# Splitting the first upcoming weight tile of `front` and of `step4` at the end of the previous step, with the buffers and semaphore start values that this needs

A Trainium2 kernel in raw Bass, reviewed for correctness before it was run.

## The reference

~~~python
import jax, jax.numpy as jnp
from jax import lax
import numpy as np
D_MODEL = 1024
BATCH = 1
SEQ = 1024
DEPTH = 1
D_MIX = D_MODEL
D_HGRN = D_MIX // 2
D_CONV = D_MIX - D_HGRN
HGRN_HEAD_DIM = 128
HGRN_HEADS = D_HGRN // HGRN_HEAD_DIM
CHUNK = 64
CONV_WIDTH = 31
CONV_PAD = CONV_WIDTH // 2
N_IN = 5 * D_HGRN + 2 * D_CONV
PEER_HEADS = 8
PEER_KEYS = 128
PEER_EXPERTS = PEER_KEYS * PEER_KEYS
PEER_TOPK = 16
PEER_DKEY = 256
PEER_HALF = PEER_DKEY // 2
PEER_BLOCK = 128
EPS = 1e-6
kernel_name = 'hgrn2_conformer_peer_hybrid_encoder'
def _rmsnorm(x, g):
    xf = x.astype(jnp.float32)
    y = xf * lax.rsqrt(jnp.mean(xf * xf, axis=-1, keepdims=True) + EPS)
    return (y * g.astype(jnp.float32)).astype(x.dtype)
def _modulate(h, shift, scale):
    return h * (1 + scale[:, None, :]) + shift[:, None, :]
def _chunk_recurrence(q, k, v, logf):
    nb, nh, L, dk = q.shape
    dv = v.shape[-1]
    nc = L // CHUNK
    q = q.reshape(nb, nh, nc, CHUNK, dk)
    k = k.reshape(nb, nh, nc, CHUNK, dk)
    logf = logf.reshape(nb, nh, nc, CHUNK, dk)
    v = v.reshape(nb, nh, nc, CHUNK, dv)
    b = jnp.cumsum(logf, axis=3)
    b_ref = b[:, :, :, CHUNK // 2 - 1:CHUNK // 2, :]
    b_last = b[:, :, :, -1:, :]
    qr = q * jnp.exp(b - b_ref)
    kr = k * jnp.exp(b_ref - b)
    scores = jnp.einsum('bhntd,bhnsd->bhnts', qr, kr)
    incl = jnp.tril(jnp.ones((CHUNK, CHUNK), dtype=bool))
    scores = jnp.where(incl, scores, 0.0)
    o_intra = jnp.einsum('bhnts,bhnsv->bhntv', scores, v)
    u = jnp.einsum('bhnsd,bhnsv->bhndv', k * jnp.exp(b_last - b), v)
    a = jnp.exp(b_last[:, :, :, 0, :])
    def step(S, inp):
        a_n, u_n = inp
        return a_n[..., None] * S + u_n, S
    S0 = jnp.zeros((nb, nh, dk, dv), jnp.float32)
    _, S_prev = lax.scan(step, S0, (jnp.moveaxis(a, 2, 0), jnp.moveaxis(u, 2, 0)))
    S_prev = jnp.moveaxis(S_prev, 0, 2)
    o_inter = jnp.einsum('bhntd,bhndv->bhntv', q * jnp.exp(b), S_prev)
    return (o_intra + o_inter).reshape(nb, nh, L, dv)
def _hgrn2(q_raw, ff_raw, fb_raw, i_raw, g_raw, lb_fwd, lb_bwd, norm_g):
    nb, L, _ = q_raw.shape
    f32 = jnp.float32
    def heads(t):
        return t.astype(f32).reshape(nb, L, HGRN_HEADS, HGRN_HEAD_DIM).transpose(0, 2, 1, 3)
    q = jax.nn.silu(heads(q_raw))
    v = heads(i_raw)
    def gates(f_raw, lb):
        z = heads(f_raw)
        lbh = lb.astype(f32).reshape(1, HGRN_HEADS, 1, HGRN_HEAD_DIM)
        logf = jnp.log(lbh + (1 - lbh) * jax.nn.sigmoid(z))
        k = (1 - lbh) * jax.nn.sigmoid(-z)
        return k, logf
    k_f, logf_f = gates(ff_raw, lb_fwd)
    k_b, logf_b = gates(fb_raw, lb_bwd)
    o_f = _chunk_recurrence(q, k_f, v, logf_f)
    flip = lambda t: jnp.flip(t, axis=2)
    o_b = flip(_chunk_recurrence(flip(q), flip(k_b), flip(v), flip(logf_b)))
    o = (o_f + o_b).transpose(0, 2, 1, 3)
    o = o * lax.rsqrt(jnp.mean(o * o, axis=-1, keepdims=True) + EPS)
    o = o * norm_g.astype(f32).reshape(HGRN_HEADS, HGRN_HEAD_DIM)
    o = o.reshape(nb, L, D_HGRN) * jax.nn.silu(g_raw.astype(f32))
    return o.astype(q_raw.dtype)
def _conv_module(a, gate, w, bias, ln_g, ln_b):
    h = a * jax.nn.sigmoid(gate)
    h = lax.conv_general_dilated(
        h, w[:, None, :].astype(h.dtype), window_strides=(1,),
        padding=[(CONV_PAD, CONV_PAD)], dimension_numbers=('NWC', 'WIO', 'NWC'),
        feature_group_count=D_CONV) + bias
    hf = h.astype(jnp.float32)
    mu = jnp.mean(hf, axis=-1, keepdims=True)
    var = jnp.mean(jnp.square(hf - mu), axis=-1, keepdims=True)
    hf = (hf - mu) * lax.rsqrt(var + EPS) * ln_g.astype(jnp.float32) + ln_b.astype(jnp.float32)
    return jax.nn.silu(hf).astype(a.dtype)
def _peer(h, wq, keys1, keys2, u_tab, v_tab):
    nb, L, D = h.shape
    q = (h @ wq).reshape(nb, L, PEER_HEADS, PEER_DKEY)
    q1, q2 = q[..., :PEER_HALF], q[..., PEER_HALF:]
    s1 = jnp.einsum('blhd,kd->blhk', q1, keys1).astype(jnp.float32)
    s2 = jnp.einsum('blhd,kd->blhk', q2, keys2).astype(jnp.float32)
    v1, i1 = lax.top_k(s1, PEER_TOPK)
    v2, i2 = lax.top_k(s2, PEER_TOPK)
    cand = (v1[..., :, None] + v2[..., None, :]).reshape(nb, L, PEER_HEADS, PEER_TOPK * PEER_TOPK)
    sc, ci = lax.top_k(cand, PEER_TOPK)
    e = (jnp.take_along_axis(i1, ci // PEER_TOPK, axis=-1) * PEER_KEYS
         + jnp.take_along_axis(i2, ci % PEER_TOPK, axis=-1))
    w = jax.nn.softmax(sc, axis=-1)
    T = nb * L
    nsel = PEER_HEADS * PEER_TOPK
    hb = h.reshape(T // PEER_BLOCK, PEER_BLOCK, D)
    eb = e.reshape(T // PEER_BLOCK, PEER_BLOCK, nsel)
    wb = w.reshape(T // PEER_BLOCK, PEER_BLOCK, nsel)
    def block(args):
        hx, ex, wx = args
        u_sel = u_tab[ex]
        act = jax.nn.gelu(jnp.einsum('td,tjd->tj', hx, u_sel).astype(jnp.float32), approximate=False)
        coef = (wx * act).astype(hx.dtype)
        return jnp.einsum('tj,tjd->td', coef, v_tab[ex])
    y = lax.map(block, (hb, eb, wb))
    return y.reshape(nb, L, D)
def setup_inputs(seed: int = 0) -> dict:
    key = jax.random.key(seed)
    ks = jax.random.split(key, 24)
    nrm = jax.random.normal
    f32 = jnp.float32
    Dm = D_MODEL
    return {
        'x': nrm(ks[0], (BATCH, SEQ, Dm), f32),
        'c': nrm(ks[1], (BATCH, Dm), f32),
        'ada_w': nrm(ks[2], (DEPTH, Dm, 6 * Dm), f32) * (0.5 * Dm ** -0.5),
        'ada_b': nrm(ks[3], (DEPTH, 6 * Dm), f32) * 0.02,
        'norm_mix_g': 1.0 + 0.05 * nrm(ks[4], (DEPTH, Dm), f32),
        'w_in': nrm(ks[5], (DEPTH, Dm, N_IN), f32) * Dm ** -0.5,
        'lb_gamma_fwd': 0.1 * nrm(ks[6], (DEPTH + 1, D_HGRN), f32),
        'lb_gamma_bwd': 0.1 * nrm(ks[7], (DEPTH + 1, D_HGRN), f32),
        'hgrn_norm_g': 1.0 + 0.05 * nrm(ks[8], (DEPTH, D_HGRN), f32),
        'conv_w': nrm(ks[9], (DEPTH, CONV_WIDTH, D_CONV), f32) * CONV_WIDTH ** -0.5,
        'conv_b': 0.02 * nrm(ks[10], (DEPTH, D_CONV), f32),
        'conv_ln_g': 1.0 + 0.05 * nrm(ks[11], (DEPTH, D_CONV), f32),
        'conv_ln_b': 0.02 * nrm(ks[12], (DEPTH, D_CONV), f32),
        'w_out': nrm(ks[13], (DEPTH, D_MIX, Dm), f32) * D_MIX ** -0.5,
        'norm_ffn_g': 1.0 + 0.05 * nrm(ks[14], (DEPTH, Dm), f32),
        'peer_wq': nrm(ks[15], (DEPTH, Dm, PEER_HEADS * PEER_DKEY), f32) * Dm ** -0.5,
        'peer_keys1': nrm(ks[16], (DEPTH, PEER_KEYS, PEER_HALF), f32) * PEER_HALF ** -0.5,
        'peer_keys2': nrm(ks[17], (DEPTH, PEER_KEYS, PEER_HALF), f32) * PEER_HALF ** -0.5,
        'peer_u': nrm(ks[18], (DEPTH, PEER_EXPERTS, Dm), f32) * Dm ** -0.5,
        'peer_v': nrm(ks[19], (DEPTH, PEER_EXPERTS, Dm), f32),
        'final_ada_w': nrm(ks[20], (Dm, 2 * Dm), f32) * (0.5 * Dm ** -0.5),
        'final_ada_b': 0.02 * nrm(ks[21], (2 * Dm,), f32),
        'final_norm_g': 1.0 + 0.05 * nrm(ks[22], (Dm,), f32),
    }
def reference(x, c, ada_w, ada_b, norm_mix_g, w_in, lb_gamma_fwd, lb_gamma_bwd, hgrn_norm_g,
              conv_w, conv_b, conv_ln_g, conv_ln_b, w_out, norm_ffn_g, peer_wq, peer_keys1,
              peer_keys2, peer_u, peer_v, final_ada_w, final_ada_b, final_norm_g):
    c_act = jax.nn.silu(c)
    lb_fwd_all = jnp.cumsum(jax.nn.softmax(lb_gamma_fwd.astype(jnp.float32), axis=0), axis=0)
    lb_bwd_all = jnp.cumsum(jax.nn.softmax(lb_gamma_bwd.astype(jnp.float32), axis=0), axis=0)
    splits = [D_HGRN, 2 * D_HGRN, 3 * D_HGRN, 4 * D_HGRN, 5 * D_HGRN, 5 * D_HGRN + D_CONV]
    h = x
    for l in range(DEPTH):
        mod = c_act @ ada_w[l] + ada_b[l]
        sh1, sc1, g1, sh2, sc2, g2 = jnp.split(mod, 6, axis=-1)
        hn = _modulate(_rmsnorm(h, norm_mix_g[l]), sh1, sc1)
        proj = hn @ w_in[l]
        q_r, ff_r, fb_r, i_r, g_r, c_a, c_g = jnp.split(proj, splits, axis=-1)
        o_h = _hgrn2(q_r, ff_r, fb_r, i_r, g_r, lb_fwd_all[l], lb_bwd_all[l], hgrn_norm_g[l])
        o_c = _conv_module(c_a, c_g, conv_w[l], conv_b[l], conv_ln_g[l], conv_ln_b[l])
        mix = jnp.concatenate([o_h, o_c], axis=-1) @ w_out[l]
        h = h + g1[:, None, :] * mix
        hn2 = _modulate(_rmsnorm(h, norm_ffn_g[l]), sh2, sc2)
        ffn = _peer(hn2, peer_wq[l], peer_keys1[l], peer_keys2[l], peer_u[l], peer_v[l])
        h = h + g2[:, None, :] * ffn
    fsh, fsc = jnp.split(c_act @ final_ada_w + final_ada_b, 2, axis=-1)
    return _modulate(_rmsnorm(h, final_norm_g), fsh, fsc)
_drawn_inputs = setup_inputs
def setup_inputs(seed=0):
    import zlib
    import numpy as np
    out = dict(_drawn_inputs(seed))
    spreads = {}
    factors = {'norm_mix_g': 2.798,
     'lb_gamma_fwd': 8.0,
     'lb_gamma_bwd': 8.0,
     'hgrn_norm_g': 3.813,
     'conv_b': 16.163,
     'conv_ln_g': 11.946,
     'conv_ln_b': 29.683,
     'norm_ffn_g': 3.073}
    for name, (base, spread) in spreads.items():
        noise = np.random.default_rng([zlib.crc32(name.encode()), seed]).standard_normal(out[name].shape)
        drawn = base * np.exp(spread * noise) if base else spread * noise
        out[name] = __import__('jax').numpy.asarray(drawn.astype(out[name].dtype))
    for name, factor in factors.items():
        out[name] = (out[name] * factor).astype(out[name].dtype)
    return out
~~~

## The kernel before

This version passed the check below.

Parts that the change does not touch are left out, as marked.

~~~python
from contextlib import ExitStack
import numpy as np
import concourse.bass as bass
from concourse import mybir
F32 = mybir.dt.float32
BF16 = mybir.dt.bfloat16
F32R = mybir.dt.float32r
U32 = mybir.dt.uint32
I32 = mybir.dt.int32
ALU = mybir.AluOpType
ACT = mybir.ActivationFunctionType
AX = mybir.AxisListType
P = 128
T = 1024
D = 1024
DC = D // P
HALF = 512
HEADS = 4
CHUNK = 64
NCH = T // CHUNK
CONV_W = 31
PAD = CONV_W // 2
CONV_C = 4
DCONV = CONV_C * P
PROJ_HEAD = 5
TILES = [("sig", 0), ("glu", 0), ("sig", 1), ("glu", 1), ("ff", 0), ("fb", 0), ("sig", 2), ("glu", 2),
# ... lines 27 to 29 left out
NT = len(TILES)
ADA_AT = 2
EARLY_TAPS = 7
PE_TAPS = 6
SPLIT_AT = {(0, 11): 4, (0, 22): 5, (1, 1): 6, (1, 8): 7, (1, 17): 8, (1, 27): 9, (2, 4): 10, (2, 13): 11, (2, 23): 12,
            (3, 6): 14, (3, 10): 15}
BY_DVE = range(4, 16)
PH = 8
KEYS = 128
TOPK = 16
NB = T // P
WT = 32
EPS = 1e-6
LOWEST = -3.0e38
COL = {}
# ... lines 45 to 50 left out
NCOL = _at
KB = 1024
BASE = 16512
# ... lines 54 to 56 left out
CB = 7 * KB
# ... lines 58 to 63 left out
def by_half(ap):
    return ap.rearrange("p v (h c) -> p v h c", h=2)
def of_halves(ps):
    return ps[:, 0:HALF].rearrange("p (c v h r) -> p v h c r", c=DC // 2, v=2, h=2)[:, :, :, :, 0]
def constants(nc, m, io, sem):
    dma = sem("cols_in")
    with nc.Block() as block:
        @block.sync
        def _(sp):
            sp.dma_start(m.cols[:, :], io["cols"]).then_inc(dma, 16)
            sp.dma_start(m.keysT[:, :, :], io["keysT"]).then_inc(dma, 16)
            sp.wait_ge(dma, 32)
        @block.gpsimd
# ... lines 77 to 96 left out
def step1(nc, m, io, sem):
# ... lines 98 to 107 left out
    with ctx:
        m.hold = ExitStack()
        ps = m.ps = [m.hold.enter_context(nc.psum_tensor(f"s1_ps{v}", [P, T], F32)) for v in range(2)]
        ps_row = ctx.enter_context(nc.psum_tensor("s1_row", [P, HALF], F32))
        ps_mod = ctx.enter_context(nc.psum_tensor("s1_mod", [P, HALF], F32))
        ps_ss = ctx.enter_context(nc.psum_tensor("s1_ss", [P, T], F32))
        x_in = [sem(f"s1_x_in{k}") for k in range(DC)]
        ada_in = [sem(f"s1_ada_in{k}") for k in range(4)]
        cact_done, sq_ready, sq_used = sem("s1_cact"), sem("s1_sq_r"), sem("s1_sq_u")
        zeroed, row_ready, row_taken = sem("s1_zeroed"), sem("s1_row_r"), sem("s1_row_t")
        ss_ready, inv_ready, r_ready, mod_ready = sem("s1_ss"), sem("s1_inv"), sem("s1_r_s"), sem("s1_mod_r")
        y_ready, hi_ready, lbe, lbx = sem("s1_y_r"), sem("s1_hi"), sem("s1_lbe"), sem("s1_lbx")
        lo_ready, w_split = sem("s1_lo"), sem("s1_w_s")
        w_in, w_rounded = [sem(f"s1_w_in{s}") for s in range(2)], sem("s1_w_r")
        ahead = sem("s1_ahead")
        m.front_raw = raw_weights(m, "s2w", R0 + 112 * KB)
        block = ctx.enter_context(nc.Block())
        @block.sync
        def _(sp):
            for k in range(DC):
                sp.dma_start(x[:, k, :], io["xT"][k]).then_inc(x_in[k], 16)
            for n in range(4):
                v, ks = n % 2, slice(n // 2 * 4, n // 2 * 4 + 4)
                sp.dma_start(ada[:, v, ks, :], io["ada"][v][:, ks, :]).then_inc(ada_in[n], 16)
            sp.wait_ge(sq_used, DC)
            for n in range(2):
                sp.dma_start(raw[:, n, :], io["w_in"][n].rearrange("p k m -> p (k m)")).then_inc(w_in[n], 16)
            sp.wait_ge(row_ready, 1)
            for s in range(2):
                sp.dma_start(m.front_raw[s][:, :, :], io["w_in"][2 + s]).then_inc(ahead, 16)
            sp.wait_ge(ahead, 32)
        @block.scalar
        def _(act):
# ... lines 141 to 147 left out
            act.activation(lbt[:, 4:8, :], lbt[:, 0:4, :], ACT.Exp).then_inc(lbe, 1)
            act.wait_ge(inv_ready, 1)
            act.activation(r[:, :], r[:, :], ACT.Sqrt).then_inc(r_ready, 1)
            act.wait_ge(row_ready, 1)
            act.activation(rows[:, :], ps_row[:, :], ACT.Copy).then_inc(row_taken, 1)
            for n in range(2):
                act.wait_ge(w_in[n], 16)
                act.activation(m.w_hi[n][:, :, :].rearrange("p k m -> p (k m)"), raw[:, n, :], ACT.Copy)\
                    .then_inc(w_rounded, 1)
            for k in range(DC):
                act.wait_ge(y_ready, k + 1)
                act.activation(m.hn_hi[:, :, k, :], two(x[:, k, :]), ACT.Copy).then_inc(hi_ready, 1)
        @block.gpsimd
        def _(pool):
            for n in range(2):
                pool.wait_ge(w_rounded, n + 1)
                flat = [x[n][:, :, :].rearrange("p k m -> p (k m)") for x in (m.w_lo, m.w_hi)]
                pool.tensor_tensor(flat[0], raw[:, n, :], flat[1].bitcast(F32), ALU.subtract).then_inc(w_split, 1)
        @block.tensor
        def _(pe):
            for k in range(DC):
                pe.wait_ge(sq_ready, k + 1)
                for h in range(2):
                    mm = pe.matmul(ps_ss[:, h * HALF:(h + 1) * HALF], m.ones[:, :],
                                   sq[:, k % 2, h * HALF:(h + 1) * HALF], start=(k == 0), stop=(k == DC - 1))
                mm.then_inc(sq_used, 1)
            mm2 = pe.drain()
            mm2.then_inc(ss_ready, 1)
            pe.wait_ge(cact_done, 1)
            pe.wait_ge(zeroed, 1)
            for k in range(DC):
# ... lines 179 to 192 left out
            for k in range(DC):
                pe.wait_ge(lo_ready, k + 1)
                for s in range(2):
                    project(pe, ps[s], m.w_hi[s], m.w_lo[s], m.hn_hi, m.hn_lo, (k,))
            pe.drain()
        @block.vector
        def _(dve):
# ... lines 200 to 204 left out
            for d in range(2):
                for l in range(2):
                    dve.tensor_tensor(lbt[:, 2 * d + l, :], gam[:, d, l, :], lbt[:, 4 + d, :], ALU.subtract)
            dve.drain().then_inc(lbx, 1)
            dve.wait_ge(ss_ready, 1)
# ... lines 210 to 230 left out
            dve.drain()
            def remainder(k):
                dve.wait_ge(hi_ready, k + 1)
                dve.tensor_tensor(m.hn_lo[:, :, k, :], two(x[:, k, :]), m.hn_hi[:, :, k, :].bitcast(F32), ALU.subtract)\
# ... lines 235 to 244 left out
class Weights:
# ... lines 246 to 255 left out
    def load(self, sp, pair, s, src):
        sp.wait_ge(self.split, pair * 2 + s + 1)
        sp.dma_start(self.raw[s][:, :, :], src).then_inc(self.arrived[s], 16)
    def round(self, act, pair, s):
        act.wait_ge(self.arrived[s], pair * 16 + 16)
        act.wait_ge(self.used, pair * 2 + s + 1)
        act.activation(self.hi[s][:, :, :], self.raw[s][:, :, :], ACT.Copy).then_inc(self.rounded, 1)
    def remainder(self, pool, pair, s):
        pool.wait_ge(self.rounded, pair * 2 + s + 1)
        pool.tensor_tensor(self.lo[s][:, :, :], self.raw[s][:, :, :], self.hi[s][:, :, :].bitcast(F32),
                           ALU.subtract).then_inc(self.split, 1)
    def ready(self, pe, pair, s):
        pe.wait_ge(self.split, pair * 2 + s + 3)
def project(pe, out, w_hi, w_lo, x_hi, x_lo, ks=range(DC), halves=range(2), first=0, last=DC - 1):
    for k in ks:
        for h in halves:
# ... lines 272 to 299 left out
def front(nc, m, io, sem):
    at, col = m.at, m.col
    hd = m.head
    W = 4 * KB
# ... lines 304 to 327 left out
    with ctx:
        w = Weights(m, sem, "s2w", m.front_raw)
        ps = m.ps
        po = ctx.enter_context(nc.psum_tensor("s2_po", [P, T], F32))
        pv = ctx.enter_context(nc.psum_tensor("s2_pv", [P, T], F32))
# ... lines 333 to 356 left out
        mix_in = [sem(f"s3_mix_in{i}") for i in range(2 * HEADS - 1)]
        next_in = sem("s3_next_in")
        root, done, stored = sem("s3_root"), sem("s3_done"), sem("s3_stored")
        sums_ready, sums_taken = sem("s3_sums"), sem("s3_sums_t")
        block = ctx.enter_context(nc.Block())
        def allowed(quad, d):
            t0 = quad // 2 * CHUNK + (quad % 2 * 32 if d == 0 else 0)
            t1 = quad // 2 * CHUNK + (CHUNK if d == 0 else quad % 2 * 32 + 32)
            return slice(32 * quad, 32 * quad + 32), t0, t1
        def place(part, d, odd, i):
            first = odd if d == 0 else 1 - odd
            n = 4 * part + 2 * i + first
            return n, (NCH - 1 - n if d else n)
        def row_items(k):
            return [(v, v, k) for v in range(6)]
        FROM_DRAM = [HEADS + c for c in range(CONV_C)] + list(range(HEADS - 1))
        raw = [at(f"s3_mix{i}", [P, T], F32, f[n]) for i, n in enumerate((0, 1, 2, 3, 4, 5, 9))]
        next_w = m.next_w = [at(f"s3_next_w{i}", [P, DC, P], F32, f[12 + i]) for i in range(2)]
        next_x = m.next_x = at("s3_next_x", [P, 2, T], F32, f[10])
        split_dve = sem("s2_split_dve")
        def wait_split(engine, n):
            if n in BY_DVE:
                engine.wait_ge(split_dve, n - BY_DVE.start + 1)
            else:
                engine.wait_ge(w.split, n + 3 - (len(BY_DVE) if n >= BY_DVE.stop else 0))
        def tile_of(kind, h):
            return TILES.index((kind, h))
        @block.sync
        def _(sp):
            for n in range(2, NT):
                k = n - ADA_AT
                if 0 <= k < DC:
                    if k:
                        sp.wait_ge(ada_used, k)
                    for s in range(6):
                        sp.dma_start(ada[:, s, :], io["ada"][2 + s][:, k, :]).then_inc(ada_in[s], 16)
                src = io["w_in"][n + 2] if n + 2 < NT else io["w_out"][n + 2 - NT]
                wait_split(sp, n)
                sp.dma_start(w.raw[n % 2][:, :, :], src).then_inc(w.arrived[n % 2], 16)
            sp.wait_ge(conv_stored, 16 * CONV_C)
            for b in range(2):
                sp.wait_ge(pm_ready[b], 8 * (HEADS - 1) + 4)
                sp.wait_ge(qe_ready[b], HEADS)
            for i, k in enumerate(FROM_DRAM):
                if k < HEADS:
                    sp.wait_ge(stored, 16 * (k + 1))
                sp.dma_start(raw[i][:, :], m.mix[k]).then_inc(mix_in[i], 16)
            sp.wait_ge(o_ready, HEADS)
            for i in range(2):
                sp.dma_start(next_x[:, i, :], io["xT"][i]).then_inc(next_in, 16)
                sp.dma_start(next_w[i][:, :, :], io["w_out"][2 + i]).then_inc(next_in, 16)
            sp.wait_ge(next_in, 64)
        @block.gpsimd
        def _(pool):
            for n in range(2, 4):
                w.remainder(pool, n // 2, n % 2)
            pool.memset(hd.reset[:, :], 1.0)
            pool.drain()
            pool.memset(hd.reset[:, 0::CHUNK], 0.0)
            pool.drain().then_inc(reset_ready, 1)
            for n in range(16, 20):
                w.remainder(pool, n // 2, n % 2)
            pool.wait_ge(conv_done, CONV_C)
            for d in range(2):
                pool.memset(st[d][:, :, :], 0.0)
            pool.drain().then_inc(st_zero, 1)
            pool.wait_ge(conv_stored, 16 * CONV_C)
            for d in range(2):
                pool.memset(state[d][:, 0, :], 0.0)
            pool.drain().then_inc(state_zero, 1)
            for n in range(20, NT + 2):
                w.remainder(pool, n // 2, n % 2)
            for i, k in enumerate(FROM_DRAM):
                if i % 2 == 0:
                    pool.wait_ge(mix_hi, i + 1)
                    pool.tensor_tensor(m.hn_lo[:, :, k, :], two(raw[i][:, :]), m.hn_hi[:, :, k, :].bitcast(F32),
                                       ALU.subtract).then_inc(lo_pool, 1)
        @block.tensor
        def _(pe):
            def project_part(n, ks):
                if 0 in ks:
                    wait_split(pe, n)
                    if n == 2:
                        pe.wait_ge(evac, 1)
                    elif n == 3:
                        pe.wait_ge(glu_done, 1)
                    else:
                        pe.wait_ge(evac, n - 2)
                mm = project(pe, ps[n % 2], w.hi[n % 2], w.lo[n % 2], m.hn_hi, m.hn_lo, ks)
                if DC - 1 in ks:
                    mm.then_inc(w.used, 1)
            def project_tiles(*tiles):
                for kind, h in tiles:
                    project_part(tile_of(kind, h), range(DC))
            def ada_rows(k):
                for s in range(6):
                    pe.wait_ge(ada_in[s], 16 * (k + 1))
                for h in range(2):
                    for v in range(4):
                        pe.matmul(po[32 * v:32 * v + 1, h * HALF:(h + 1) * HALF], m.cact[:, k:k + 1],
                                  ada[:, v, h * HALF:(h + 1) * HALF], start=(k == 0), stop=(k == DC - 1))
# ... lines 458 to 542 left out
                pe.wait_ge(diag_made, 1)
                pe.wait_ge(mod_taken, 1)
                pe.wait_ge(glu_done, CONV_C)
                for k in range(PE_TAPS):
                    for h in range(2):
                        pe.matmul(pv[:, h * HALF:(h + 1) * HALF], tap_diag[:, k, :], hp[:, k + h * HALF:k + (h + 1) * HALF],
                                  start=(k == 0), stop=(k == PE_TAPS - 1))
                pe.drain().then_inc(pe_taps_done, 1)
            w.begin(pe)
            pe.sem_inc(w.used, 2)
            for s in range(2):
                pe.sem_inc(w.arrived[s], 16)
            pe.wait_ge(zeroed, 1)
            for n in range(2, 16):
                project_part(n, range(DC))
                if 0 <= n - ADA_AT < DC:
                    ada_rows(n - ADA_AT)
                    if n - ADA_AT == DC - 1:
                        pe.drain().then_inc(row_ready, 1)
                if n == ADA_AT + DC:
                    columns()
            conv_taps()
            means(range(CONV_C - 1))
            project_tiles(("g", 0), ("q", 2))
            means((CONV_C - 1,))
# ... lines 568 to 585 left out
            def mix_part(k):
                for n in range(2):
                    mm = project(pe, ps[n], w.hi[n], w.lo[n], m.hn_hi, m.hn_lo, (k,), first=FROM_DRAM[0], last=HEADS - 1)
                return mm
            for n in range(2):
                wait_split(pe, NT + n)
            pe.wait_ge(evac, NT - 1)
            for i, k in enumerate(FROM_DRAM):
                if i % 2 == 0:
                    pe.wait_ge(lo_pool, i // 2 + 1)
# ... lines 596 to 605 left out
        def _(act):
            def round_tile(n):
                w.round(act, n // 2, n % 2)
            def sigmoid(c):
                act.wait_ge(w.used, tile_of("sig", c) + 3)
                if c:
                    act.wait_ge(glu_done, c)
                act.activation(sig[:, :], ps[0][:, :], ACT.Sigmoid).then_inc(sig_ready, 1)
                act.drain().then_inc(evac, 1)
            def linear(c):
                act.wait_ge(w.used, tile_of("glu", c) + 3)
                act.wait_ge(glu_done, c)
                act.activation(abuf[:, :], ps[1][:, :], ACT.Copy).then_inc(a_ready, 1)
                act.drain().then_inc(evac, 1)
            def forget(h, d):
                n = tile_of(("ff", "fb")[d], h)
                act.wait_ge(w.used, n + 3)
                if h:
                    act.wait_ge(factors[d], h)
# ... lines 625 to 628 left out
            def query(h):
                n = tile_of("q", h)
                act.wait_ge(w.used, n + 3)
                if h >= 2:
                    act.wait_ge(qe_ready[1], h - 1)
# ... lines 634 to 636 left out
            def value(h):
                n = tile_of("v", h)
                act.wait_ge(w.used, n + 3)
                if h:
                    act.wait_ge(v_turned, h)
# ... lines 642 to 644 left out
            def keep_value():
                n = tile_of("v", 1)
                act.wait_ge(w.used, n + 3)
                act.activation(o[:, :], ps[n % 2][:, :], ACT.Copy)
                act.drain().then_inc(evac, 1)
# ... lines 650 to 653 left out
            def gate(h):
                n = tile_of("g", h)
                act.wait_ge(w.used, n + 3)
                if h:
                    act.wait_ge(done, h)
# ... lines 659 to 699 left out
            def keys_turned(h):
                for d in range(2):
                    for half in range(2):
                        act.wait_ge(pm_ready[half], 8 * h + d + 1)
                        act.activation(kt[d][:, 4 * half:4 * half + 4, :],
                                       pm[half].rearrange("p (b v) -> p b v", b=4), ACT.Copy)
                        act.drain().then_inc(pm_used[half], 1)
            def values_turned(h):
                act.wait_ge(v_turned, h + 1)
                act.activation(vtok[:, :, :], po[:, :].rearrange("p (b v) -> p b v", b=NB), ACT.Copy)
                act.drain().then_inc(vtok_ready, 1)
            def store_head(h):
# ... lines 712 to 724 left out
                act.wait_ge(var_ready, 1)
                act.activation(r[:, :], pv[:, :], ACT.Ln, scale=1.0 / DCONV, bias=m.eps[:, 0:1]).then_inc(var_taken, 1)
                act.drain()
                act.activation(r[:, :], r[:, :], ACT.Exp, scale=-0.5).then_inc(conv_root, 1)
            def conv_out():
                for c in range(CONV_C):
                    act.wait_ge(xr, c + 1)
                    lg, lb = COL["ln_g"][0] + c, COL["ln_b"][0] + c
                    act.activation(acc[:, c, :], acc[:, c, :], ACT.Silu, scale=m.cols[:, lg:lg + 1],
                                   bias=m.cols[:, lb:lb + 1])
                    act.drain()
                    act.dma_start(m.mix[HEADS + c], acc[:, c, :]).then_inc(conv_stored, 16)
            round_tile(2)
            sigmoid(0)
            round_tile(3)
            sigmoid(1)
            round_tile(4)
            linear(1)
            round_tile(5)
            forget(0, 0)
            round_tile(6)
            forget(0, 1)
            round_tile(7)
            logs(0)
            sigmoid(2)
            round_tile(8)
            linear(2)
            round_tile(9)
            query(0)
            round_tile(10)
            value(0)
            round_tile(11)
            take_rows()
            sigmoid(3)
            round_tile(12)
            linear(3)
            round_tile(13)
            query(1)
            round_tile(14)
            keep_value()
            round_tile(15)
            act.wait_ge(mod_ready, 1)
            at_w = COL["conv_w"][0] + (CONV_C - 1) * CONV_W
            for k in range(PE_TAPS):
                act.activation(tap_diag[:, k, :], m.ident[:, :], ACT.Copy, scale=m.cols[:, at_w + k:at_w + k + 1])
            act.drain().then_inc(diag_made, 1)
            for d in range(2):
                power(0, d)
                state_power(0, d)
            act.wait_ge(w.used, tile_of("fb", 1) + 3)
            for n in (16, 17):
                round_tile(n)
            forget(1, 0)
            forget(1, 1)
            gate(0)
            round_tile(18)
            query(2)
            round_tile(19)
# ... lines 783 to 791 left out
            forget(2, 0)
            round_tile(21)
            keys_turned(1)
            root_of(0)
# ... lines 796 to 798 left out
            value(2)
            round_tile(22)
            store_head(0)
            gate(1)
            round_tile(23)
            next_powers(2)
            square_of(1)
            forget(3, 0)
            round_tile(24)
            keys_turned(2)
            root_of(1)
            values_turned(2)
            forget(3, 1)
            round_tile(25)
            logs(3)
            store_head(1)
            query(3)
            round_tile(26)
            next_powers(3)
            square_of(2)
            value(3)
            round_tile(27)
            keys_turned(3)
            root_of(2)
            values_turned(3)
            gate(2)
            round_tile(28)
            store_head(2)
            gate(3)
            round_tile(29)
            act.wait_ge(w.used, NT + 2)
            for i, k in enumerate(FROM_DRAM):
                act.wait_ge(mix_in[i], 16)
                act.activation(m.hn_hi[:, :, k, :], two(raw[i][:, :]), ACT.Copy).then_inc(mix_hi, 1)
            square_of(3)
            root_of(3)
            act.wait_ge(done, HEADS)
            act.activation(m.hn_hi[:, :, HEADS - 1, :], two(o[:, :]), ACT.Copy).then_inc(mix_hi, 1)
            act.wait_ge(stored, 16 * (HEADS - 1))
        @block.vector
        def _(dve):
            cw = m.cols[:, COL["conv_w"][0]:COL["conv_w"][1]].rearrange("p (c k) -> p c k", c=CONV_C)
            bias = m.cols[:, COL["conv_b"][0]:COL["conv_b"][1]]
            def prepare(h):
                for d in range(2):
                    dve.wait_ge(k_ready[d], h + 1)
                    dve.tensor_scalar(kk[d][:, :], kk[d][:, :], m.omlb[:, d, h:h + 1], None, ALU.mult)
                    dve.wait_ge(log_ready[d], h + 1)
# ... lines 847 to 861 left out
            def gated(c):
                dve.wait_ge(sig_ready, c + 1)
                if c:
                    dve.wait_ge(a_ready, c)
                src = abuf if c else ps[1]
                dve.tensor_tensor(hp[:, PAD:PAD + T], src[:, :], sig[:, :], ALU.mult).then_inc(glu_done, 1)
                dve.drain()
            def remainder(n):
                dve.wait_ge(w.rounded, n + 1)
                dve.tensor_tensor(w.lo[n % 2][:, :, :], w.raw[n % 2][:, :, :], w.hi[n % 2][:, :, :].bitcast(F32),
                                  ALU.subtract).then_inc(split_dve, 1)
            def taps(c, ks):
                first = PE_TAPS if c == CONV_C - 1 else 0
                for k in ks:
                    if (c, k) in SPLIT_AT:
                        remainder(SPLIT_AT[c, k])
                    if k == first:
                        dve.tensor_scalar(work[:, :], hp[:, k:k + T], cw[:, c, k:k + 1], bias[:, c:c + 1], ALU.mult, ALU.add)
# ... lines 880 to 930 left out
            for h in range(HEADS):
# ... lines 932 to 962 left out
                else:
                    for i, k in enumerate(FROM_DRAM):
                        if i % 2:
                            dve.wait_ge(mix_hi, i + 1)
                            dve.tensor_tensor(m.hn_lo[:, :, k, :], two(raw[i][:, :]), m.hn_hi[:, :, k, :].bitcast(F32),
                                              ALU.subtract).then_inc(lo_dve, 1)
                dve.wait_ge(o_ready, h + 1)
                if h:
# ... lines 971 to 978 left out
            dve.wait_ge(mix_hi, len(FROM_DRAM) + 1)
            dve.tensor_tensor(m.hn_lo[:, :, HEADS - 1, :], two(o[:, :]), m.hn_hi[:, :, HEADS - 1, :].bitcast(F32),
                              ALU.subtract).then_inc(lo_dve, 1)
def step4(nc, m, io, sem):
    at = m.at
# ... lines 984 to 989 left out
    with ctx:
        w = Weights(m, sem, "s4w", m.next_w)
        ps = m.ps
        m.pu = m.hold.enter_context(nc.psum_tensor("s4_pu", [P, 2, HALF], F32))
        ps_q = [m.pu[:, s, :] for s in range(2)]
        ps_ss = ctx.enter_context(nc.psum_tensor("s4_ss", [P, T], F32))
# ... lines 996 to 1000 left out
        def _(sp):
            for k in range(2, DC):
                if k >= 4:
                    w.load(sp, k // 2, k % 2, io["w_out"][k])
                sp.wait_ge(h1_ready, k - 1)
                sp.dma_start(x[:, k % 2, :], io["xT"][k]).then_inc(x_in[k % 2], 16)
            for s in range(2):
                w.load(sp, DC // 2, s, io["wq"][s])
            for k in range(DC):
                sp.wait_ge(h1_ready, k + 1)
                sp.dma_start(m.h1[k], h1[:, k, :]).then_inc(stored, 16)
            sp.wait_ge(stored, 16 * DC)
        @block.scalar
        def _(act):
            w.round(act, 1, 0)
            w.round(act, 1, 1)
            for k in range(DC):
                if k >= 2:
                    w.round(act, (k + 2) // 2, k % 2)
                act.wait_ge(h1_ready, k + 1)
                if k >= 2:
                    act.wait_ge(sq_used, k - 1)
                act.activation(sq[:, k % 2, :], h1[:, k, :], ACT.Square).then_inc(sq_ready, 1)
            act.wait_ge(ss_ready, 1)
            act.activation(r[:, :], ps_ss[:, :], ACT.Ln, scale=1.0 / D, bias=m.eps[:, 0:1])
            act.drain()
            act.activation(r[:, :], r[:, :], ACT.Exp, scale=-0.5).then_inc(root, 1)
            for k in range(DC):
                act.wait_ge(xn_ready, k + 1)
                act.activation(m.hn_hi[:, :, k, :], two(y[:, k, :]), ACT.Identity, bias=m.mods[:, 3, k:k + 1])\
                   .then_inc(y_hi, 1)
        @block.gpsimd
        def _(pool):
            for k in range(2, DC + 2):
                w.remainder(pool, k // 2, k % 2)
        @block.tensor
        def _(pe):
            def sums(k):
                pe.wait_ge(sq_ready, k + 1)
                for h in range(2):
                    mm = pe.matmul(ps_ss[:, h * HALF:(h + 1) * HALF], m.ones[:, :],
                                   sq[:, k % 2, h * HALF:(h + 1) * HALF], start=(k == 0), stop=(k == DC - 1))
                mm.then_inc(sq_used, 1)
            w.begin(pe)
            pe.sem_inc(w.used, 2)
            for s in range(2):
                pe.sem_inc(w.arrived[s], 16)
                pe.sem_inc(x_in[s], 16)
            for k in range(2, DC):
                w.ready(pe, k // 2, k % 2)
                pe.wait_ge(h1_ready, k - 1)
                project(pe, ps[k % 2], w.hi[k % 2], w.lo[k % 2], m.hn_hi, m.hn_lo).then_inc(w.used, 1)
                if k == 2:
                    sums(0)
                sums(k - 1)
            sums(DC - 1)
            pe.drain().then_inc(ss_ready, 1)
            for s in range(2):
                w.ready(pe, DC // 2, s)
            for k in range(DC):
                pe.wait_ge(y_lo, k + 1)
                for s in range(2):
                    project(pe, ps_q[s], w.hi[s], w.lo[s], m.hn_hi, m.hn_lo, (k,), (0,))
            pe.drain()
        @block.vector
        def _(dve):
            for k in range(DC):
                dve.wait_ge(w.used, k + 3)
                dve.wait_ge(x_in[k % 2], 16 * (k // 2 + 1))
                dve.scalar_tensor_tensor(h1[:, k, :], ps[k % 2][:, :], m.mods[:, 2, k:k + 1], x[:, k % 2, :],
                                         ALU.mult, ALU.add).then_inc(h1_ready, 1)
            dve.wait_ge(root, 1)
            def remainder(k):
                dve.wait_ge(y_hi, k + 1)
                dve.scalar_tensor_tensor(m.hn_lo[:, :, k, :], two(y[:, k, :]), m.mods[:, 3, k:k + 1],
                                         m.hn_hi[:, :, k, :].bitcast(F32), ALU.add, ALU.subtract).then_inc(y_lo, 1)
            for k in range(DC):
                dve.scalar_tensor_tensor(y[:, k, :], h1[:, k, :], m.mods[:, 4, k:k + 1], r[:, :], ALU.mult, ALU.mult)\
                   .then_inc(xn_ready, 1)
                if k >= 2:
                    remainder(k - 2)
            for k in range(DC - 2, DC):
                remainder(k)
CAND_RANGES = ((0, 1, 16), (1, 4, 8), (4, 8, 4), (8, 16, 1))
CANDS = sum((a1 - a0) * nb for a0, a1, nb in CAND_RANGES)
# ... lines 1086 to 1099 left out
PICK_STEPS = 6
# ... lines 1101 to 1141 left out
SPARSE = 4
RANKED = (0, 1, 2, 4, 5, 6, 3, 7)
MADE_PICKS = 2
QT = 2 * PH
DENSE = (4, 5, 6, 7)
RING = 8
SIDE = 2
SIDE_ROWS = 40
# ... lines 1150 to 1163 left out
V_LEAD = 6
KEPT = 8
V_TILES = list(range(KEYS - KEPT, KEYS)) + list(range(KEYS - KEPT))
SPARSE_OPS = 2 * SPARSE * P - SIDE_ROWS
RANK_AT, RANK_TILES = -9, 17
HOT_AT, HOT_TILES = (28, 54, 79, 101), (20, 20, 18, 17)
SIDE_AT, SIDE_TILES = 26, 74
# ... lines 1171 to 1187 left out
def step6(nc, m, io, sem):
    at = m.at
    UR = 4
    VG, VR = 4, 2
    CR = 8
    GR = 6
    WG = 8
# ... lines 1195 to 1246 left out
    with ctx:
        pu = m.pu
        pw = ctx.enter_context(nc.psum_tensor("s6_pw", [P, 2, HALF], F32))
# ... lines 1250 to 1279 left out
        UNITS = 33
# ... lines 1281 to 1285 left out
        UNTIL_V = sparse_by(KEYS - 1)
# ... lines 1287 to 1289 left out
        def _(sp):
# ... lines 1291 to 1293 left out
            for n in range(-QT, KEYS):
# ... lines 1295 to 1297 left out
                else:
                    sp.wait_ge(wq.used, 2 * PH + 1 + i // 2)
                sp.dma_start(ut[n % UR][:, :, :], io["wq"][i] if n < 0 else io["u_tiles"][n]).then_inc(u_in[n % UR], 16)
                for i in range(MADE_PICKS, len(RANKED)):
                    if n == (UR - QT if i == MADE_PICKS else UR if i == MADE_PICKS + 1 else rank_tile(i - 2, 24) + UR):
# ... lines 1303 to 1332 left out
            def load_v(n):
                if n == 1:
                    sp.wait_ge(u_done, QT + KEYS)
                if n >= VR:
                    sp.wait_ge(v_done, VG * (n - VR + 1))
                sp.dma_start(vt[n % VR][:, :, :], io["v_tiles"][V_TILES[VG * n] // VG]).then_inc(v_in[n % VR], 16)
            load_w(0)
            for n in range(VR):
# ... lines 1341 to 1360 left out
            for h in (1, 0):
                for k in range(DC):
                    sp.wait_ge(done[h], k + 1)
                    sp.dma_start(io["out"][k][:, h * HALF:(h + 1) * HALF], y[:, h, k, :]).then_inc(stored[h], 16)
            for h in range(2):
                sp.wait_ge(stored[h], 16 * DC)
# ... lines 1367 to 1402 left out
        def _(pe):
# ... lines 1404 to 1472 left out
            for h in range(1, PH):
                for s in range(2):
                    wq.ready(pe, h, s)
                    pe.wait_ge(q_ready, h * 2 + s + 1)
                    project(pe, pu[:, s, :], wq.hi[s], wq.lo[s], m.hn_hi, m.hn_lo, halves=(0,)).then_inc(wq.used, 1)
                    if s:
                        scores(h, 0)
# ... lines 1480 to 1520 left out
            def turn_y(b):
# ... lines 1522 to 1524 left out
                mm.then_inc(y_turned, 1)
            def squares(h, ks):
                for k in ks:
                    pe.wait_ge(sq_ready[h], k + 1)
# ... lines 1529 to 1544 left out
        def _(act):
# ... lines 1546 to 1560 left out
            def dense_query(i):
                act.wait_ge(u_done, i + 1)
                if i >= 2:
                    act.wait_ge(sd_made, i - 1)
                act.activation(gst[i % 2][:, :], pu[:, i % 2, :], ACT.Copy).then_inc(gelu_done, 1)
            def take_scores(i):
                act.wait_ge(sd_made, i + 1)
# ... lines 1568 to 1611 left out
            def diagonal(j):
                if j == 0:
                    act.wait_ge(coef_ready, 1)
                if j >= 4:
                    act.wait_ge(side_done, j - 3)
                act.activation(diag[j % 4][:, :], m.ident[:, :], ACT.Copy, scale=dot[0][:, j:j + 1]).then_inc(diag_ready, 1)
            def take_y():
                act.wait_ge(side_done, SIDE_ROWS)
                act.activation(hB[:, 0, :], py[:, :], ACT.Copy).then_inc(y_taken, 1)
            def query(h, s):
                act.wait_ge(wq.used, h * 2 + s + 3)
                if h:
                    act.wait_ge(sc_made, h * 2 + s - 1)
                act.activation(q[s][:, :], pu[:, s, :], ACT.Copy).then_inc(q_ready, 1)
            def store_scores(h, s):
                act.wait_ge(sc_taken, h * 2 + s + 3)
# ... lines 1628 to 1636 left out
            for turned, b, src in ((1, 1, py[:, :]), (3, 3, pu[:, :, :].rearrange("p a t -> p (a t)")),
                                   (4, 2, pw[:, :, :].rearrange("p a t -> p (a t)"))):
                act.wait_ge(h_turned, turned)
                act.activation(hB[:, b, :], src, ACT.Copy).then_inc(h_kept, 1)
            softmax(0)
            for s in range(2):
# ... lines 1643 to 1669 left out
            for s in range(2):
                act.wait_ge(w_stored[s], 16 * ((HALF // WT) // 2 - s))
                act.wait_ge(g_stored[s], 16 * (KEYS - KEPT) // 2)
            def square(h, ks):
                for k in ks:
                    act.wait_ge(h2_ready[h], k + 1)
# ... lines 1676 to 1700 left out
        def _(dve):
# ... lines 1702 to 1907 left out
            LEAD = 6
# ... lines 1909 to 1935 left out
STEPS = (step1, front, step4, step6)
def encoder_layer(nc, io, out, steps=4, scratch="Internal"):
    m = Mem()
    m.at = lambda name, shape, dt, off: nc.alloc_sbuf_tensor_at(name, shape, dt, offset=off)
    m.arena = nc.alloc_sbuf_tensor("arena", [P, (C0 + CB - BASE) // 4], F32)
# ... lines 1941 to 1968 left out
    dram = lambda name, shape: nc.dram_tensor(name, shape, F32, kind=scratch).ap()
# ... lines 1970 to 1974 left out
    for n, step in enumerate((constants,) + STEPS[:steps]):
        sems = []
        def sem(name):
            sems.append(nc.alloc_semaphore(name))
# ... lines 1979 to 1982 left out
def kernel(**inputs):
# ... lines 1984 to 1987 left out
    io = {k: nc.dram_tensor(f"in_{k}", v.shape, mybir.dt.from_np(v.dtype), kind="ExternalInput").ap()
          for k, v in arrays.items()}
    out = nc.dram_tensor("out_T", (DC, P, T), F32, kind="ExternalOutput").ap()
# ... lines 1991 to 2025 left out
~~~

## The change

The first weight tile that `front` and `step4` project is loaded one step ahead, but its rounding and remainder used to happen at the start of the step that uses it, so TensorE waited for them. This version does that split at the tail of the preceding step, into separate pairs `m.first` and `m.second`, and the first projection reads those pairs. The later step no longer rounds or splits tile 2. TensorE instead raises `w.rounded` and `w.split` by one, so that the remaining counts keep their numbering.

~~~diff
--- before.py
+++ after.py
@@ -118,9 +118,10 @@
         ss_ready, inv_ready, r_ready, mod_ready = sem("s1_ss"), sem("s1_inv"), sem("s1_r_s"), sem("s1_mod_r")
         y_ready, hi_ready, lbe, lbx = sem("s1_y_r"), sem("s1_hi"), sem("s1_lbe"), sem("s1_lbx")
         lo_ready, w_split = sem("s1_lo"), sem("s1_w_s")
         w_in, w_rounded = [sem(f"s1_w_in{s}") for s in range(2)], sem("s1_w_r")
-        ahead = sem("s1_ahead")
+        ahead, first_hi = sem("s1_ahead"), sem("s1_first_hi")
+        m.first = [at(f"s1_first{i}", [P, DC, P], F32R, F0 + (56 + 4 * i) * KB) for i in range(2)]
         m.front_raw = raw_weights(m, "s2w", R0 + 112 * KB)
         block = ctx.enter_context(nc.Block())
         @block.sync
         def _(sp):
@@ -156,14 +157,18 @@
                     .then_inc(w_rounded, 1)
             for k in range(DC):
                 act.wait_ge(y_ready, k + 1)
                 act.activation(m.hn_hi[:, :, k, :], two(x[:, k, :]), ACT.Copy).then_inc(hi_ready, 1)
+            act.wait_ge(ahead, 32)
+            act.activation(m.first[0][:, :, :], m.front_raw[0][:, :, :], ACT.Copy).then_inc(first_hi, 1)
         @block.gpsimd
         def _(pool):
             for n in range(2):
                 pool.wait_ge(w_rounded, n + 1)
                 flat = [x[n][:, :, :].rearrange("p k m -> p (k m)") for x in (m.w_lo, m.w_hi)]
                 pool.tensor_tensor(flat[0], raw[:, n, :], flat[1].bitcast(F32), ALU.subtract).then_inc(w_split, 1)
+            pool.wait_ge(first_hi, 1)
+            pool.tensor_tensor(m.first[1][:, :, :], m.front_raw[0][:, :, :], m.first[0][:, :, :].bitcast(F32), ALU.subtract)
         @block.tensor
         def _(pe):
             for k in range(DC):
                 pe.wait_ge(sq_ready, k + 1)
@@ -370,9 +375,11 @@
         def row_items(k):
             return [(v, v, k) for v in range(6)]
         FROM_DRAM = [HEADS + c for c in range(CONV_C)] + list(range(HEADS - 1))
         raw = [at(f"s3_mix{i}", [P, T], F32, f[n]) for i, n in enumerate((0, 1, 2, 3, 4, 5, 9))]
-        next_w = m.next_w = [at(f"s3_next_w{i}", [P, DC, P], F32, f[12 + i]) for i in range(2)]
+        next_w = m.next_w = [at(f"s3_next_w{i}", [P, DC, P], F32, f[13 - i]) for i in range(2)]
+        m.second = [at(f"s3_second{i}", [P, DC, P], F32R, f[n]) for i, n in enumerate((16, 8))]
+        second_in, second_hi = sem("s3_second_in"), sem("s3_second_hi")
         next_x = m.next_x = at("s3_next_x", [P, 2, T], F32, f[10])
         split_dve = sem("s2_split_dve")
         def wait_split(engine, n):
             if n in BY_DVE:
@@ -400,17 +407,17 @@
             for i, k in enumerate(FROM_DRAM):
                 if k < HEADS:
                     sp.wait_ge(stored, 16 * (k + 1))
                 sp.dma_start(raw[i][:, :], m.mix[k]).then_inc(mix_in[i], 16)
+            sp.dma_start(next_w[0][:, :, :], io["w_out"][2]).then_inc(second_in, 16)
             sp.wait_ge(o_ready, HEADS)
             for i in range(2):
                 sp.dma_start(next_x[:, i, :], io["xT"][i]).then_inc(next_in, 16)
-                sp.dma_start(next_w[i][:, :, :], io["w_out"][2 + i]).then_inc(next_in, 16)
-            sp.wait_ge(next_in, 64)
+            sp.dma_start(next_w[1][:, :, :], io["w_out"][3]).then_inc(next_in, 16)
+            sp.wait_ge(next_in, 48)
         @block.gpsimd
         def _(pool):
-            for n in range(2, 4):
-                w.remainder(pool, n // 2, n % 2)
+            w.remainder(pool, 1, 1)
             pool.memset(hd.reset[:, :], 1.0)
             pool.drain()
             pool.memset(hd.reset[:, 0::CHUNK], 0.0)
             pool.drain().then_inc(reset_ready, 1)
@@ -430,8 +437,10 @@
                 if i % 2 == 0:
                     pool.wait_ge(mix_hi, i + 1)
                     pool.tensor_tensor(m.hn_lo[:, :, k, :], two(raw[i][:, :]), m.hn_hi[:, :, k, :].bitcast(F32),
                                        ALU.subtract).then_inc(lo_pool, 1)
+            pool.wait_ge(second_hi, 1)
+            pool.tensor_tensor(m.second[1][:, :, :], next_w[0][:, :, :], m.second[0][:, :, :].bitcast(F32), ALU.subtract)
         @block.tensor
         def _(pe):
             def project_part(n, ks):
                 if 0 in ks:
@@ -441,9 +450,10 @@
                     elif n == 3:
                         pe.wait_ge(glu_done, 1)
                     else:
                         pe.wait_ge(evac, n - 2)
-                mm = project(pe, ps[n % 2], w.hi[n % 2], w.lo[n % 2], m.hn_hi, m.hn_lo, ks)
+                hi, lo = m.first if n == 2 else (w.hi[n % 2], w.lo[n % 2])
+                mm = project(pe, ps[n % 2], hi, lo, m.hn_hi, m.hn_lo, ks)
                 if DC - 1 in ks:
                     mm.then_inc(w.used, 1)
             def project_tiles(*tiles):
                 for kind, h in tiles:
@@ -551,8 +561,10 @@
             w.begin(pe)
             pe.sem_inc(w.used, 2)
             for s in range(2):
                 pe.sem_inc(w.arrived[s], 16)
+            pe.sem_inc(w.rounded, 1)
+            pe.sem_inc(w.split, 1)
             pe.wait_ge(zeroed, 1)
             for n in range(2, 16):
                 project_part(n, range(DC))
                 if 0 <= n - ADA_AT < DC:
@@ -733,9 +745,8 @@
                     act.activation(acc[:, c, :], acc[:, c, :], ACT.Silu, scale=m.cols[:, lg:lg + 1],
                                    bias=m.cols[:, lb:lb + 1])
                     act.drain()
                     act.dma_start(m.mix[HEADS + c], acc[:, c, :]).then_inc(conv_stored, 16)
-            round_tile(2)
             sigmoid(0)
             round_tile(3)
             sigmoid(1)
             round_tile(4)
@@ -830,8 +841,10 @@
             for i, k in enumerate(FROM_DRAM):
                 act.wait_ge(mix_in[i], 16)
                 act.activation(m.hn_hi[:, :, k, :], two(raw[i][:, :]), ACT.Copy).then_inc(mix_hi, 1)
             square_of(3)
+            act.wait_ge(second_in, 16)
+            act.activation(m.second[0][:, :, :], next_w[0][:, :, :], ACT.Copy).then_inc(second_hi, 1)
             root_of(3)
             act.wait_ge(done, HEADS)
             act.activation(m.hn_hi[:, :, HEADS - 1, :], two(o[:, :]), ACT.Copy).then_inc(mix_hi, 1)
             act.wait_ge(stored, 16 * (HEADS - 1))
@@ -1011,9 +1024,8 @@
                 sp.dma_start(m.h1[k], h1[:, k, :]).then_inc(stored, 16)
             sp.wait_ge(stored, 16 * DC)
         @block.scalar
         def _(act):
-            w.round(act, 1, 0)
             w.round(act, 1, 1)
             for k in range(DC):
                 if k >= 2:
                     w.round(act, (k + 2) // 2, k % 2)
@@ -1030,9 +1042,9 @@
                 act.activation(m.hn_hi[:, :, k, :], two(y[:, k, :]), ACT.Identity, bias=m.mods[:, 3, k:k + 1])\
                    .then_inc(y_hi, 1)
         @block.gpsimd
         def _(pool):
-            for k in range(2, DC + 2):
+            for k in range(3, DC + 2):
                 w.remainder(pool, k // 2, k % 2)
         @block.tensor
         def _(pe):
             def sums(k):
@@ -1045,12 +1057,15 @@
             pe.sem_inc(w.used, 2)
             for s in range(2):
                 pe.sem_inc(w.arrived[s], 16)
                 pe.sem_inc(x_in[s], 16)
+            pe.sem_inc(w.rounded, 1)
+            pe.sem_inc(w.split, 1)
             for k in range(2, DC):
                 w.ready(pe, k // 2, k % 2)
                 pe.wait_ge(h1_ready, k - 1)
-                project(pe, ps[k % 2], w.hi[k % 2], w.lo[k % 2], m.hn_hi, m.hn_lo).then_inc(w.used, 1)
+                hi, lo = m.second if k == 2 else (w.hi[k % 2], w.lo[k % 2])
+                project(pe, ps[k % 2], hi, lo, m.hn_hi, m.hn_lo).then_inc(w.used, 1)
                 if k == 2:
                     sums(0)
                 sums(k - 1)
             sums(DC - 1)
~~~

## The check

The check is the build for the chip, then a run in the instruction-level simulator with its race detector on. The run must end, and the outputs must be finite and agree with the reference within bounds. The ways it can end:

A. it passes
B. a data race: two accesses to the same memory (SBUF, PSUM or DRAM) that nothing orders, a PSUM bank conflict among them
C. a semaphore race: a wait that different increments can meet, or an increment or clear that is not ordered with a wait and can change what the wait sees
D. deadlock or hang: instructions wait on each other for ever, whether the build finds the cycle, the simulator stops, or the run times out
E. NaN or inf turns up in an output or on the way
F. wrong values: finite, but they differ from the reference by more than the check allows
G. a read of memory that was never written or still holds another tile's data, or an access out of bounds
H. the build refuses the kernel: no space, an operand or instruction that the hardware rules do not allow, or a check of the builder such as low-precision accumulation
I. the chip stops the program with an error

## The review, before the run

**Counts in `front`.** The class keeps "tile n is split" as `split >= n + 3`, "rounded" as `n + 1` and "used" as `n + 3`. The old first tile was n = 2, so `begin` must leave `split` at 4 and `rounded` at 2. The two new increments give 5 and 3. `round_tile(3)` makes `rounded` 4, which meets `remainder(pool, 1, 1)`, and that makes `split` 6. Tile 4 still needs `arrived[0] >= 48` (32 plus one DMA) and `used >= 5`. The totals are right. `step4` has the same arithmetic: tile 3 onward, and the `wq` loads at 9 and 10.

**Order of the new increments (least trusted).** TensorE runs `pe.sem_inc(w.arrived[s], 16)` first, then `pe.sem_inc(w.rounded, 1)`, then `pe.sem_inc(w.split, 1)`.

- ScalarE's `round_tile(3)` waits only for `arrived[1] >= 32` and `used >= 4`, both reached before the two new increments. Its increment of `rounded` is therefore unordered with TensorE's. The first wait on `rounded` is for 4 and needs both, so this pair is harmless in itself.
- GpSimd's `remainder(pool, 1, 1)` passes at `rounded >= 4`. That orders it after TensorE's `rounded` increment, but not after the `split` increment that follows. Its own `.then_inc(self.split, 1)` is concurrent with TensorE's.
- The sync engine waits in between: `wait_split(sp, 2)` is `w.split >= 5`. From 4, either TensorE's increment or GpSimd's tile-3 increment meets it. Nothing earlier on the sync queue settles which.

In `step4`, `w.load(sp, 2, 0, ...)` also waits for `split >= 5`. The earlier `h1_ready` waits reach TensorE only as far as `x_in[1]`, before its `split` increment. The ambiguity is the same.

Before the change the visible counts were ordered. GpSimd's first `split` increment followed `round(2)`, which followed `arrived`, the last of TensorE's start-up increments on these semaphores. Data is not endangered, because `raw[0]` was last read in the previous step. A detector that demands a unique set of increments per wait would still object.

**Tail of the previous step.** The last GpSimd operations, which write `m.first[1]` and `m.second[1]`, carry no increment and no drain. TensorE reads them in the next block, so the step boundary must complete them. The explicit `pe.drain()` at the ends of `step1` and `step4` leaves some doubt. An all-engine barrier that drains would close it.

**Buffers.** `m.first` takes 56–64 KB above `F0`, and `front` must not write there until tile 2 has been projected. `m.second` takes `f[16]` and `f[8]` after `square_of(3)`. `next_w[0]` moves to `f[13]` and is loaded before `o_ready`. The other tenants are not in view. Swapping `f[12]` and `f[13]` looks like a choice based on lifetimes, but an overlap remains possible.

**Checked and found safe.**
- `act.wait_ge(ahead, 32)` covers both early DMAs before ScalarE reads `front_raw[0]`.
- `first_hi` and `second_hi` order each subtraction after its rounding.
- `second_in` has one DMA and a wait for 16.
- `next_in` has three DMAs and a wait for 48.
- The early `w_out[2]` load waits for nothing that depends on `second_hi`, so there is no cycle.
- `hi, lo = m.first if n == 2` matches the tile in `front_raw[0]` (`w_in[2]`), and `m.second` matches `w_out[2]`.
- Shapes are `[P, DC, P]` in F32R, like the normal pairs, and the rounding and subtraction are unchanged, so numerics hold.
- Omitting `round(2)` leaves `w.hi[0]` stale, but tile 2 no longer reads it. `round(4)` waits for tile 2's use.

Chances: A 32%, B 14%, C 44%, D 2%, E 1%, F 3%, G 2%, H 1%, I 1%.

Forecast: C

## The result

The version failed with a semaphore race.

~~~text
SemaphoreRace: Pool (I-693) increments semaphore 103:s2w_split from 5 to 6 and is not ordered after SP (I-569)'s wait for it >= 5, which can be met by PE (I-755) (incremented it to 5) and also by this update: on hardware the wait may pass after either.
~~~

## The repair

A later version passed the same check. Against the failing version:

~~~diff
--- before.py
+++ after.py
@@ -552,24 +552,24 @@
             def conv_taps():
                 pe.wait_ge(diag_made, 1)
                 pe.wait_ge(mod_taken, 1)
                 pe.wait_ge(glu_done, CONV_C)
                 for k in range(PE_TAPS):
                     for h in range(2):
                         pe.matmul(pv[:, h * HALF:(h + 1) * HALF], tap_diag[:, k, :], hp[:, k + h * HALF:k + (h + 1) * HALF],
                                   start=(k == 0), stop=(k == PE_TAPS - 1))
                 pe.drain().then_inc(pe_taps_done, 1)
+            pe.sem_inc(w.rounded, 1)
+            pe.sem_inc(w.split, 1)
             w.begin(pe)
             pe.sem_inc(w.used, 2)
             for s in range(2):
                 pe.sem_inc(w.arrived[s], 16)
-            pe.sem_inc(w.rounded, 1)
-            pe.sem_inc(w.split, 1)
             pe.wait_ge(zeroed, 1)
             for n in range(2, 16):
                 project_part(n, range(DC))
                 if 0 <= n - ADA_AT < DC:
                     ada_rows(n - ADA_AT)
                     if n - ADA_AT == DC - 1:
                         pe.drain().then_inc(row_ready, 1)
                 if n == ADA_AT + DC:
                     columns()
@@ -1047,25 +1047,25 @@
                 w.remainder(pool, k // 2, k % 2)
         @block.tensor
         def _(pe):
             def sums(k):
                 pe.wait_ge(sq_ready, k + 1)
                 for h in range(2):
                     mm = pe.matmul(ps_ss[:, h * HALF:(h + 1) * HALF], m.ones[:, :],
                                    sq[:, k % 2, h * HALF:(h + 1) * HALF], start=(k == 0), stop=(k == DC - 1))
                 mm.then_inc(sq_used, 1)
+            pe.sem_inc(w.rounded, 1)
+            pe.sem_inc(w.split, 1)
             w.begin(pe)
             pe.sem_inc(w.used, 2)
             for s in range(2):
                 pe.sem_inc(w.arrived[s], 16)
                 pe.sem_inc(x_in[s], 16)
-            pe.sem_inc(w.rounded, 1)
-            pe.sem_inc(w.split, 1)
             for k in range(2, DC):
                 w.ready(pe, k // 2, k % 2)
                 pe.wait_ge(h1_ready, k - 1)
                 hi, lo = m.second if k == 2 else (w.hi[k % 2], w.lo[k % 2])
                 project(pe, ps[k % 2], hi, lo, m.hn_hi, m.hn_lo).then_inc(w.used, 1)
                 if k == 2:
                     sums(0)
                 sums(k - 1)
             sums(DC - 1)
~~~

## Which parts matter

Each of these was run through the same check:

- only the part of the repair at lines 561 to 561 (from `w.begin(pe)`) of the failing version: failed with a data race ("RaceCondition: Single-core race (core 0) / WRITE(w_hi1_65) without proper synchronization with prior op READ(w_hi1_65) which is Pool instruction #20, but this WRITE is only synchronized with Pool instructions through #19. / Prior Instruction I-693 :  PL TensorTensor wait:S[s2w_rounded]>=4 out=[dt.float32r@w_lo1_67_set:[[1024, 128], [1, 1024]]] in=[dt.float32@s2w_raw1_171_set:[[1024, 128], [1, 1024]], dt.float32@w_hi1_65_set:[[1024, 128], [1, 1024]]] op=AluOpType.subtract  update:S[s2w_split]++1")
- only the part of the repair at lines 565 to 566 (from `pe.sem_inc(w.rounded, 1)`) of the failing version: deadlocked ("DeadlockException: Deadlock detected! / simulate(): machine quiescent with 9 timeline(s) still parked — deadlock: /   core 0 I-3133: parked on SemWait { wait: SyncWait { sync_type: semaphore, id: 104, ant_name: Some("s2w_used"), wait_mode: sem_ge_imm, wait_value: Some(5), wait_reg: None }, receive_overhead_ns: 4 }")
- the repair without its part at lines 561 to 561 (from `w.begin(pe)`) of the failing version: deadlocked ("DeadlockException: Deadlock detected! / simulate(): machine quiescent with 9 timeline(s) still parked — deadlock: /   core 0 I-3133: parked on SemWait { wait: SyncWait { sync_type: semaphore, id: 104, ant_name: Some("s2w_used"), wait_mode: sem_ge_imm, wait_value: Some(5), wait_reg: None }, receive_overhead_ns: 4 }")
- the repair without its part at lines 565 to 566 (from `pe.sem_inc(w.rounded, 1)`) of the failing version: failed with a data race ("RaceCondition: Single-core race (core 0) / WRITE(w_hi1_65) without proper synchronization with prior op READ(w_hi1_65) which is Pool instruction #20, but this WRITE is only synchronized with Pool instructions through #19. / Prior Instruction I-693 :  PL TensorTensor wait:S[s2w_rounded]>=4 out=[dt.float32r@w_lo1_67_set:[[1024, 128], [1, 1024]]] in=[dt.float32@s2w_raw1_171_set:[[1024, 128], [1, 1024]], dt.float32@w_hi1_65_set:[[1024, 128], [1, 1024]]] op=AluOpType.subtract  update:S[s2w_split]++1")
- the repair without its part at lines 1056 to 1056 (from `w.begin(pe)`) of the failing version: deadlocked ("DeadlockException: Deadlock detected! / simulate(): machine quiescent with 12 timeline(s) still parked — deadlock: /   core 0 I-4479: parked on SemWait { wait: SyncWait { sync_type: semaphore, id: 103, ant_name: Some("s4w_split"), wait_mode: sem_ge_imm, wait_value: Some(5), wait_reg: None }, receive_overhead_ns: 0 }")
- the repair without its part at lines 1061 to 1062 (from `pe.sem_inc(w.rounded, 1)`) of the failing version: failed with a semaphore race ("SemaphoreRace: Pool (I-4583) waits for semaphore $102 s4w_rounded >= 4, which can be met by PE (I-4598) (incremented it to 1), PE (I-4602) (incremented it to 3), Activation (I-4519) (incremented it to 4) and also by PE (I-4598) (incremented it to 1), PE (I-4602) (incremented it to 3), PE (I-4610) (incremented it to 5): on hardware the wait may pass after either.")

## Why

**The lines.** In `front`, TensorE ends its start-up with

`pe.sem_inc(w.rounded, 1)`
`pe.sem_inc(w.split, 1)`

These stand after `w.begin(pe)`, `pe.sem_inc(w.used, 2)` and the increments of `w.arrived`. They replace the counts that rounding and splitting tile 2 used to give.

**The arithmetic.** `w.begin` leaves `s2w_split` at 4, since the message has PE (I-755) bring it to 5. It leaves `rounded` at 2: a run above shows PE steps to 1 and then 3 for `s4w_rounded`, which uses the same class.

The sync engine's first wait is `wait_split(sp, 2)`. Tile 2 is not in `BY_DVE`, so it asks for 2 + 3 = 5. The other unit of `split` comes from `w.remainder(pool, 1, 1)`, which is I-693. The printed instruction waits for `s2w_rounded` >= 4, writes `w_lo1` and raises `s2w_split`.

GpSimd reaches 4 with begin's 2, TensorE's 1 and ScalarE's 1 from `round_tile(3)`. ScalarE needs only `arrived[1]` and `used` >= 4, both raised before the two new lines. GpSimd is therefore ordered after TensorE's `rounded` increment but not after the `split` increment that follows it. From 4, either increment can satisfy the sync engine. That is the message. The simulator happened to run TensorE's first.

**The repair.** It moves both increments ahead of `w.begin(pe)`. ScalarE's `round_tile(3)` now waits for counts that TensorE raises after its `split` increment. GpSimd waits for ScalarE, so its increment always comes after the 5. The wait now has one possible set of increments, which is an ordering cure and not only a silenced check.

**The runs of parts.** Insertion and removal in `front` are one move.

- Insertion alone, or the repair without the removal in `front`, leaves the counts one too high. TensorE then supplies `rounded` 4 by itself (1 + 2 + 1), and `split` reaches 6 without GpSimd. The tool reports a data race on `w_hi1` against I-693. Which later write it names is not shown.
- Removal alone, or the repair without the insertion in `front`, leaves them one too low and deadlocks. ScalarE's order is `round_tile(3)`, which gives `rounded` 3, then `sigmoid(1)`, which waits for `used` 5, then `round_tile(4)`. TensorE's first projection stands at `split` 5, and GpSimd's first instruction waits for `rounded` 4. So `sigmoid(1)` waits for TensorE, TensorE for GpSimd, and GpSimd for the rounding queued behind `sigmoid(1)`. The parked wait on `used` 5 fits this; its engine is not printed.
- In `step4`, no increments at all deadlocks on `s4w_split` >= 5. Both sets together give a semaphore race: the wait for `s4w_rounded` >= 4 can be met by ScalarE's unit or by TensorE's late one.

**Not settled.** No run has `front` repaired and `step4` left as it failed. By reading, `w.load(sp, 2, 0, ...)` waits for `split` 5 and has the same two candidates (not run). Swapping the two lines, `split` before `rounded`, should also order GpSimd after TensorE's `split` increment (not run).

The new buffers, the reordered `next_w`, `second_in`, `first_hi` and the choice of `hi, lo` are unchanged in the version that passed, and have nothing to do with the failure.

## On a chip

By the code shown, probably only the checker objects. If GpSimd's unit released the sync engine early, the DMA would refill `raw[0]`, whose tile 2 was already consumed in the previous step, and its next wait on `split`, `wait_split(sp, 3)` for 6, needs both units whatever their order. This rests on reading the code and the totals; no chip run is shown. The early passing itself is possible, since the Trainium skill's "Trainium Architecture — The Big Picture" says the engines run in parallel and synchronise only through semaphores.

## The review in hindsight

The review was right, and named the pair of increments and the wait that the tool reported. The deciding step was to ask what GpSimd's wait orders it after: it found that the wait "orders it after TensorE's `rounded` increment, but not after the `split` increment that follows". It then put the sync engine's wait for 5 beside the two candidates: "From 4, either TensorE's increment or GpSimd's tile-3 increment meets it."

It also kept the data question apart ("Data is not endangered"), which the totals support.

One real flaw is the weighing. Having shown two unordered increments that can meet one wait, it still left 32% for a pass, though the check includes a race detector. Another 14% went to a data race; the buffers and the step boundary were among its open doubts, and the version that passed kept those lines unchanged. Its claim that `step4` has the same ambiguity is sound by reading but was not run.

## What to carry to other kernels

When work moves out of a step and its semaphore counts are replaced by plain increments, check where those increments stand as well as what they add up to. For each wait, list every set of increments that could bring the count up to it; if more than one set can, the wait is ambiguous even when the total is right. Two unordered increments that the wait needs both of are not such a case. Raise start values before the increments that release the other engines, and move them as one piece: in the runs above a duplicate set raced and a missing set deadlocked.
